# Transformer block: normalisation, forgetting attention, gated convolution mix, gated feed-forward layer

A Trainium2 kernel in Tile, and a series of changes to it. Each change is traced through the code, then its result is given.

Weights arrive in a fixed stream of chunks. `load` prefetches them, and `split` cuts each into an F32R high part on ScalarE (VectorE for the first chunks) and a low part on VectorE, with two slots each for tags `wh` and `wl`, so that `mm3` can form each product from three partial products whose matmuls are kept in program order. The attention loop runs scores, transposes and `attend` over 32 units, spreads the late projections between them through `fill`, and evacuates PSUM banks drawn from rings of one-slot tags. Gates, one half of the convolution and much of the feed-forward layer use a seven-product block scheme (`PROD`) whose operands include in-place block sums (of `xt` for the gates and the convolution) and weight forms made in DRAM by `make_forms`, with the DMA steps that are due issued at each `slot()`. Small jobs, most of them for VectorE and ScalarE, wait in the lists `later` and `behind`. Tile orders conflicting tile accesses, and `keep` and `after_split` add ordering within an engine.

## The inputs

The reference program's inputs, by name, type and shape:

~~~text
x: float32 [1, 512, 1024]
norm_mix_g: float32 [1, 1024]
w_in: float32 [1, 1024, 5128]
b_f: float32 [1, 8]
b_gate: float32 [1, 2048]
conv_mix_w: float32 [1, 3, 512]
w_out_conv: float32 [1, 512, 1024]
w_out_attn: float32 [1, 512, 1024]
w_o: float32 [1, 1024, 1024]
norm_ffn_g: float32 [1, 1024]
w_up: float32 [1, 1024, 5632]
conv_ffn_w: float32 [1, 3, 5632]
w_down: float32 [1, 2816, 1024]
norm_f_g: float32 [1024]
~~~

## The kernel

This version passes the check below. Parts that the changes do not touch are left out, as marked.

~~~python
from contextlib import ExitStack
import concourse.bass as bass
import concourse.tile as tile
from concourse import mybir
from concourse.masks import make_identity
from concourse._compat import with_exitstack
F32 = mybir.dt.float32
F32R = mybir.dt.float32r
AF = mybir.ActivationFunctionType
ALU = mybir.AluOpType
P = 128
D = 1024
S = 512
KB = D // P
NT = S // P
H = 8
HD = 64
CW = 512
FFN = 2816
NP = FFN // P
EPS = 1e-6
AHEAD = 3
LOOK = 7
NRAW = {"raw": AHEAD + 1, "rf": 4, "rg": 2}
NWARM = 8
NPP = 4
NCT = 5
BIG = 1e30
PADL, PADR = 16, 120
QK = 48
G1, G2, GF, BG, CM, CF, BF = 0, 8, 16, 24, 40, 52, 184
ME, MO = 185, 186
NV = 187
VW = 4 * HD + H
VB = 4 * HD
VOFF = 64
PADW = {"h": 32, "l": 16}
PHASES = ((0, 12), (12, NP))
NG = 42
NF = 7
STEPS = (
# ... lines 42 to 46 left out
GJ = 0
GATES = tuple(((j, q), (j, q + 1)) for j in range(GJ, KB) for q in (0, 2))
CB = (1,)
CONV = tuple(((c, q), (c, q + 1)) for c in CB for q in (0, 2))
PLAIN = [(m, k) for m in (6, 7) for k in range(*PHASES[1])]
PCUTS = (0, 8, 12, 20)
SUP = ((1, 2, 5), (14, 17))
XF = (26, 0)
UPD = tuple(tuple(((j, q), (j, q + 1)) for j in js for q in (0, 2)) for js in SUP)
DOUBLES = CONV + GATES + UPD[0] + STEPS[0] + UPD[1] + STEPS[1]
NU = [len(CONV + GATES), len(CONV + GATES + UPD[0] + STEPS[0])]
ND = [NU[i] + len(UPD[i]) for i in range(2)]
GROUPS = {"gate": (2, 5, (0, 2, 5, 9, 13, 17, 21, 25, 29)), "up0": (2, 4, 1), "up1": (2, 4, 1), 0: (2, (0, 3, 14, 18, 22, 26), 1), 1: (2, 3, 1)}
@with_exitstack
def block_kernel(ctx, tc, xT, vecs, xv, win, wmix, wo, wup, wst, wdp, outT):
    nc = tc.nc
    PSUM = bass.MemoryType.PSUM
    cp = ctx.enter_context(tc.tile_pool(name="cp", bufs=1))
    wp = ctx.enter_context(tc.tile_pool(name="wp", bufs=2))
    ps = ctx.enter_context(tc.tile_pool(name="ps", bufs=1, space=PSUM))
    def keep(ins):
        return tc.keep_in_program_order(ins)
    def bank(i, name):
        return ps.tile([P, S], F32, tag=f"b{i}", name=name)
    def ring(*ids):
        st = [0]
        def f(name):
            st[0] += 1
            return bank(ids[(st[0] - 1) % len(ids)], name)
        return f
    vec = cp.tile([P, NV], F32, tag="vec", name="vec")
    def col(i):
        return vec[:, i : i + 1]
    ident = cp.tile([P, P], F32, tag="ident", name="ident")
    make_identity(nc, ident)
    ones = cp.tile([P, P], F32, tag="ones", name="ones")
    nc.vector.memset(ones, 1.0)
    onesr = cp.tile([P, P], F32R, tag="onesr", name="onesr")
    nc.vector.tensor_copy(onesr, ones)
    tbl = cp.tile([4 * H, 1], F32, tag="tbl", name="tbl")
# ... lines 87 to 90 left out
    def wi(i):
        return (f"in{i}", win[i], D)
# ... lines 93 to 98 left out
    def step_chunks(n):
        m = len(DOUBLES[n])
        return [(f"P{n}", wst[n, :, : 3 * m * P], 3 * m * P), (f"F{n}", n, 4 * m * P)]
# ... lines 102 to 127 left out
    held = dict.fromkeys(NRAW, 0)
    def after_split():
        st = ExitStack()
        for ins in order.values():
            st.enter_context(tc.issue_after(ins))
        return st
    def tag_of(k):
        return "raw" if stream[k][0][0] != "F" or k < k_mix else "rf" if k >= ff0 else "rg"
    def load(upto):
        for k in range(len(raws), min(upto, len(stream) - 1) + 1):
# ... lines 138 to 142 left out
            raw = pools[tag].tile([P, D], F32, tag=tag, name=f"raw_{nm}", bufs=NRAW[tag])
            keep(nc.sync.dma_start(raw[:, :ncol], made[src] if nm[0] == "F" else src))
            raws.append(raw[:, :ncol])
    dr = ctx.enter_context(tc.tile_pool(name="dr", bufs=1, space=bass.MemoryType.DRAM))
    made, todo_bg = {}, []
    def make_forms(n0, n1, key, start=0):
        size, step, shift = GROUPS[key]
        start += make_forms.slot
        cuts = [n0]
        for n in range(n0 + 1, n1 + 1):
            if n == n1 or n - cuts[-1] == size or len(DOUBLES[n]) != len(DOUBLES[cuts[-1]]):
                cuts.append(n)
        for g, (a, b) in enumerate(zip(cuts, cuts[1:])):
            m = len(DOUBLES[a]) * P
            f = dr.tile([P, b - a, 4 * m], F32, tag=f"f{a}", name=f"f{a}")
            w = wst[a:b].rearrange("n p c -> p n c")
            x0, x1, x2 = w[:, :, 3 * m : 5 * m], w[:, :, 5 * m : 7 * m], w[:, :, 7 * m : 8 * m]
            for n in range(a, b):
                made[n] = f[:, n - a, :]
            def put(dst, src):
                return lambda: keep(nc.sync.dma_start(dst, src))
            def add(dst, src):
                def f():
                    with tc.issue_after(make_forms.add) if make_forms.add is not None else ExitStack():
                        make_forms.add = keep(nc.gpsimd.dma_start(dst, src, accum_op=ALU.add)).ins
                return f
            f0, f1, f2 = f[:, :, : 2 * m], f[:, :, 2 * m : 3 * m], f[:, :, 3 * m :]
            ops = (put(f0, x0), add(f0, x1), put(f1, f[:, :, :m]), add(f1, x1[:, :, m:]), put(f2, f1), add(f2, x2))
            at = start + (shift * g if isinstance(shift, int) else shift[g])
            todo_bg.extend((at + (step * k if isinstance(step, int) else step[k]), op) for k, op in enumerate(ops))
        todo_bg.sort(key=lambda w: w[0])
    make_forms.slot = 0
    make_forms.add = None
    def slot():
        while todo_bg and todo_bg[0][0] <= make_forms.slot:
            todo_bg.pop(0)[1]()
        make_forms.slot += 1
    def run_later(k, us):
        n = 0
        while n < len(later):
            if later[n][0] <= k and later[n][1] <= us + 0.1:
                us -= later[n][1]
                with after_split():
                    later.pop(n)[3]()
            elif later[n][0] <= k:
                return
            else:
                n += 1
    def flush(banks=None):
        def wanted(w):
            return set(w[2]) & set(banks) if banks is not None else True
        while any(map(wanted, later)):
            n = next(n for n, w in enumerate(later) if banks is None or wanted(w) or w[0] < len(parts))
            with after_split():
                later.pop(n)[3]()
    def flush_only(tags):
        while n := [n for n, w in enumerate(later) if set(w[2]) & set(tags)]:
            with after_split():
                later.pop(n[0])[3]()
    def split(hl=None):
        k = len(parts)
        if k == len(stream):
            return
        nm, _, ncol = stream[k]
        load(k + LOOK)
        if hl is None:
            hl = []
            for x in "hl":
                if k == 0:
                    wp.tile([P, PADW[x]], F32, tag=f"pad{x}", name=f"pad_{x}")
                w0 = VOFF if k < KB else 0
                hl.append(wp.tile([P, D], F32R, tag=f"w{x}", name=f"w{x}_{nm}", bufs=2)[:, w0 : w0 + ncol])
        hi, lo = hl
        raw = raws[k]
        cuts = [(slice(0, ncol), raw)] if k else [(slice(VB, ncol), raw[0]), (slice(0, VB), raw[1])]
        if k == 1:
            keep(nc.vector.tensor_copy(hi, raw))
        elif k:
            ins = nc.scalar.activation(hi, raw, AF.Copy)
            order["hi"] = ins.ins
            if k < KB:
                keep(ins)
        for cs, r in cuts:
            if k == 0:
                keep(nc.vector.tensor_copy(hi[:, cs], r))
            ins = nc.vector.tensor_sub(lo[:, cs], r, hi.bitcast(F32)[:, cs])
            order["lo"] = ins.ins
            if k < KB:
                keep(ins)
        if k >= KB:
            held[tag_of(k)] -= 1
        parts.append((hi, lo))
        if any(("e",) in w[2] for w in later):
            run_later(k, {"u": 4.2, "P": 1.6, "F": 1.2}[nm[0]])
            return
        run_later(k, {"u": 1.7, "P": 1.6, "F": 0.75, "i": 3.0, "m": 3.0, "d": 0 if nm == "dp1" else 2.1}.get(nm[0], 3.5))
    def chunk(name, hl=None):
        k = chunk.n
        chunk.n += 1
        assert stream[k][0] == name
        if len(parts) == k:
            split(hl)
        return parts[k]
    chunk.n = 0
    def mm3(out, wh, wl, xh, xl, start, stop):
        n = out.shape[-1]
        cut = [slice(a, a + 2 * P) for a in range(0, n, 2 * P)] if n > 2 * P else [slice(0, n)]
        trio = ((wh, xh), (wl, xh), (wh, xl))
        for i, (w, x) in enumerate(trio):
            for c, cs in enumerate(cut):
                keep(nc.tensor.matmul(
                    out[:, cs], w, x[:, cs],
                    start=start and i == 0 and c == 0,
                    stop=stop and i == 2 and c == len(cut) - 1,
                ))
# ... lines 258 to 272 left out
    ex = cp.tile([P, 2 * NT], F32, tag="ex", name="ex")
# ... lines 274 to 276 left out
    def rstd_col(sums, n, bc, name, root=False):
# ... lines 278 to 284 left out
        ms = cp.tile([P, NT], F32, tag="ms", name=f"ms_{name}", bufs=2)
        if root:
            nc.scalar.activation(ms[:, :n], pc[:, :n], AF.Sqrt, scale=1.0 / D, bias=eps)
            rc = cp.tile([P, NT], F32, tag="rc", name=f"rc_{name}", bufs=2)
# ... lines 289 to 291 left out
        rc = cp.tile([P, NT], F32, tag="rc", name=f"rc_{name}", bufs=2)
# ... lines 293 to 318 left out
    def rstd_sb(pb, name):
        rb = cp.tile([P, S], F32, tag="rb", name=f"rb_{name}")
        nc.scalar.activation(rb, pb, AF.Copy)
        return rb
    ab = ExitStack()
    abp = ab.enter_context(tc.tile_pool(name="abp", bufs=1))
    abp.tile([P, PADL], F32, tag="pad", name="pad_ab")
    xgh = abp.tile([P, KB, S], F32R, tag="xgh", name="xgh")
    xgl = abp.tile([P, KB, S], F32R, tag="xgl", name="xgl")
    oth = abp.tile([P, 4, S], F32R, tag="oth", name="oth")
    otl = abp.tile([P, 4, S], F32R, tag="otl", name="otl")
    ych = abp.tile([P, 4, S], F32R, tag="ych", name="ych")
    ycl = abp.tile([P, 4, S], F32R, tag="ycl", name="ycl")
    yg = ExitStack()
    yp = yg.enter_context(tc.tile_pool(name="yp", bufs=1))
    xt = yp.tile([P, KB, S], F32, tag="xt", name="xt")
    xp0 = ctx.enter_context(tc.tile_pool(name="xp0", bufs=1, side="right"))
    def x_tiles(name):
        t = xp0.tile([P, 2 * KB * S + PADR], F32R, tag="x1hl", name=name)
        h, l = t[:, : KB * S], t[:, KB * S :]
        return h.rearrange("p (a b) -> p a b", b=S), l, l[:, : KB * S].rearrange("p (a b) -> p a b", b=S)
    xvt = xp0.tile([P, 2 * KB * S + PADR], F32, tag="x1hl", name="xv")
    QPOS = (0, 2, 1, 3)
    KOFF = 4 * S + QK
    at = ExitStack()
    ap = at.enter_context(tc.tile_pool(name="ap", bufs=1, side="right"))
    def ct(name):
        return ap.tile([P, S], F32, tag="ct", name=name, bufs=NCT)
    strip = ap.tile([P, S], F32, tag="strip", name="strip")
# ... lines 348 to 357 left out
    v2 = ap.tile([P, NT, 4, 2, 2, HD], F32R, tag="v2", name="v2")
    def pair_of(t, a):
        return t[:, a : a + 2 * S].rearrange("p (a b) -> p a b", b=S)
# ... lines 361 to 365 left out
    XA, XV = KB + VW, 2 * S + H
# ... lines 367 to 381 left out
    def square_x(kb):
# ... lines 383 to 385 left out
        sq = ap.tile([P, S], F32, tag="pp", name=f"sq{kb}", bufs=NPP)
        keep(nc.scalar.activation(sq, xs[kb], AF.Square))
        keep(nc.vector.tensor_add(ssq, ssq, sq))
    xq = xt.rearrange("p (q b) (h c) -> p q (b h) c", b=2, h=2)
    def x_sum(q, i):
        b11, b12, b21, b22 = (xq[:, q : q + 2, i, :] for i in range(4))
        if i < 2:
            a, b = ((b11, b11), (b12, b22))[i]
            keep(nc.vector.tensor_sub(a, b, b12))
        else:
            a, b = ((b22, b11), (b21, b22))[i - 2]
            keep(nc.vector.scalar_tensor_tensor(a, b, -1.0, a, op0=ALU.mult, op1=ALU.subtract))
# ... lines 398 to 400 left out
    for kb in range(KB):
# ... lines 402 to 405 left out
        def x_hi():
            for cs in cuts:
                keep(nc.scalar.activation(xgh[:, kb, cs], x[:, cs], AF.Copy, scale=g1[:, kb : kb + 1]))
# ... lines 409 to 422 left out
        for i in {KB - 3: (0,), KB - 2: (1,), KB - 1: (2, 3)}.get(kb, ()):
            x_sum(0, i)
        def vmm(t, x, w, start, stop, parts=(0, 1)):
            xk = x[:, kb, t * P : (t + 1) * P]
            if 0 in parts:
# ... lines 428 to 442 left out
        else:
            for t in range(NT):
                for i, (x, w) in enumerate(trio):
                    vmm(t, x, w, False, i == 2)
                if t == 0:
                    rc1 = rstd_col([ssq], NT, 6, "n1")
    def proj(idx, name, evac, bank, n=2):
        st = {}
        def part(i):
            if i == 0:
                st["w"] = chunk(f"in{idx}")
                st["p"] = bank(f"p_{name}")
            wh, wl = st["w"]
            for kb in range(KB * i // n, KB * (i + 1) // n):
                ks = slice(kb * P, (kb + 1) * P)
                mm3(st["p"], wh[:, ks], wl[:, ks], xgh[:, kb, :], xgl[:, kb, :], kb == 0, kb == KB - 1)
            if i == n - 1:
                while len(parts) < chunk.n + 2:
                    split()
                with after_split():
                    evac(st["p"])
        return [lambda i=i: part(i) for i in range(n)]
    xth, xtl_, xtl = x_tiles("xtq")
    QB = [xth[:, 2 * i : 2 * i + 2, :] for i in range(2)]
    KBt = [xth[:, 2 * i : 2 * i + 2, :] for i in (2, 3)]
    AUX = (HD, 0)
# ... lines 469 to 473 left out
    QT, KA = {}, {}
    def put_f(dst, f0, eng):
        eng.dma_start(dst.bitcast(F32), fr[f0 : f0 + H + 1 : H, :].bitcast(F32))
    def evac_qk(pr, isq):
        def f(p):
            nm = f"{'q' if isq else 'k'}{pr}"
            t = ct(f"t_{nm}")
            if isq:
                nc.vector.scalar_tensor_tensor(t, p, -(HD ** -0.5), rb1, op0=ALU.mult, op1=ALU.mult)
            else:
                nc.vector.tensor_mul(t, p, rb1)
            a = pair_of(xtl_, (pr % 2) * 2 * S + (0 if isq else KOFF))
            b = (QB if isq else KBt)[pr % 2]
            (QT if isq else KA)[pr] = a
            af = a.bitcast(F32)
            for e in range(2):
                own, other = slice(e * HD, (e + 1) * HD), slice((1 - e) * HD, (2 - e) * HD)
                second = (b[own, e, :], a[other, e, :])
                cp2, lo = second if isq else second[::-1]
                nc.scalar.activation(a[own, e, :], t[own, :], AF.Copy)
                nc.gpsimd.tensor_scalar(cp2, t[own, :], 1.0, 0.0, op0=ALU.mult, op1=ALU.add)
                nc.vector.tensor_sub(lo, t[own, :], af[own, e, :])
                f0 = 2 * pr + e + (2 * H if isq else 0)
                r = AUX[e] + (0 if isq else 2)
                put_f(b[r : r + 2, e, :], f0, nc.gpsimd if pr else nc.scalar if isq else nc.sync)
        return f
    def taps(u, z, w):
        nc.scalar.activation(u, z, AF.Copy, scale=col(w + 2))
        nc.vector.scalar_tensor_tensor(
            u[:, 1:], z[:, : S - 1], col(w + 1), u[:, 1:], op0=ALU.mult, op1=ALU.add
        )
        nc.vector.scalar_tensor_tensor(
            u[:, 2:], z[:, : S - 2], col(w), u[:, 2:], op0=ALU.mult, op1=ALU.add
        )
    cst, behind = {}, []
    def evac_cc(i):
        def f(p):
            cst[i] = ct(f"cc{i}")
            nc.vector.tensor_mul(cst[i], p, rb1)
        return f
    def evac_cin(i):
        def f(p):
            z, u = ct(f"z{i}"), ct(f"u{i}")
            nc.vector.tensor_mul(z, p, rb1)
            nc.gpsimd.tensor_mul(z, z, cst[i])
            cst[i] = u
            def u_rows():
                cst[i] = xt[:, CB.index(i // 2) * 2 + i % 2, :]
                nc.gpsimd.tensor_mul(cst[i], u, rb1)
            def tap():
                taps(u, z, CM + 3 * i)
                if i // 2 in CB:
                    behind.append(u_rows)
            behind.append(tap)
        return f
    def evac_cb(i):
        def f(p):
            y = ct(f"y{i}")
            nc.vector.tensor_mul(y, p, rb1)
            nc.gpsimd.tensor_mul(y, y, cst[i])
            behind.append(lambda: behind.append(lambda: split_y(i, y)))
        return f
    def split_y(i, y):
        nc.scalar.activation(ych[:, i, :], y, AF.Copy)
        nc.vector.tensor_sub(ycl[:, i, :], y, ych.bitcast(F32)[:, i, :])
    PT, PA = {}, {}
    KR = (HD + 4, P)
    def scores(pr, e, qb):
        n = (qb + 1) * P
        nn = max(n, 256)
        qs = slice(qb * P, (qb + 1) * P)
        s = bank_s(f"s{pr}{e}{qb}")
        keep(nc.tensor.matmul(s[:, :nn], QT[pr][:, e, qs], KA[pr][:, e, :nn], start=True, stop=False))
        keep(nc.tensor.matmul(
            s[:, :nn], QB[pr % 2][: KR[e], e, qs], KBt[pr % 2][: KR[e], e, :nn], start=False, stop=True
        ))
        m = ap.tile([P, 4], F32, tag="m", name=f"m{pr}{e}{qb}", bufs=6)
        nc.vector.tensor_tensor_reduce(
            s[:, :n], s[:, :n], strip[:, S - n :], 1.0, 3.0e38, ALU.add, ALU.min, m[:, 0:1]
        )
        pt = ap.tile([P, S], F32, tag="pp", name=f"pp{pr}{e}{qb}", bufs=NPP)
# ... lines 555 to 558 left out
        nc.vector.reciprocal(m[:, 2:3], m[:, 1:2])
        nc.gpsimd.tensor_scalar(pt[:, :n], pt[:, :n], m[:, 2:3], 0.0, op0=ALU.mult, op1=ALU.add)
        PA[pr, e, qb] = pt
    def transp(pr, e, qb):
        n = (qb + 1) * P
        half, r = qb // 2, qb % 2
        if r == 0:
            PT[pr, e, half] = [
                ap.tile([P, 2 * half + 2, 2 * P], F32R, tag=f"pt{x}{half}", name=f"pt{x}{pr}{e}{half}", bufs=2)
                for x in "hl"
            ]
        th, tl = PT[pr, e, half]
        pt = PA.pop((pr, e, qb))
        tp = bank_t(f"tp{pr}{e}{qb}")
        for kb in range(qb + 1):
            ks = slice(kb * P, (kb + 1) * P)
            keep(nc.tensor.transpose(tp[:, ks], pt[:, ks], ident))
        rs = slice(r * P, (r + 1) * P)
        src = tp[:, :n].rearrange("p (a b) -> p a b", b=P)
        nc.scalar.activation(th[:, : qb + 1, rs], src, AF.Copy)
        nc.vector.tensor_sub(tl[:, : qb + 1, rs], src, th.bitcast(F32)[:, : qb + 1, rs])
    def attend(pr, half):
        o = acc(f"o{pr}{half}")
        nk = 2 * half + 2
        for e in range(2):
            parts_ = PT.pop((pr, e, half))
            for i, x in enumerate(parts_):
                for kb in range(nk):
                    c0 = P if kb == nk - 1 else 0
                    w = v2[:, kb, pr, e, :, :].rearrange("p a b -> p (a b)")
                    keep(nc.tensor.matmul(
                        o[:, 2 * P * e + c0 : 2 * P * (e + 1)], w, x[:, kb, c0:],
                        start=e == 0 and kb == 0 and i == 0, stop=e == 1 and kb == nk - 1 and i == 1,
                    ))
        oc = ap.tile([P, 2 * P], F32, tag="oc", name=f"oc{pr}{half}")
        for e in range(2):
            own, other = slice(e * HD, (e + 1) * HD), slice((1 - e) * HD, (2 - e) * HD)
            cs = slice(2 * P * e, 2 * P * (e + 1))
            nc.scalar.activation(oc[own], o[other, cs], AF.Copy)
            nc.vector.tensor_add(oc[own], o[own, cs], oc[own])
        hs = slice(half * 2 * P, (half + 1) * 2 * P)
        nc.scalar.activation(oth[:, pr, hs], oc, AF.Copy)
        nc.vector.tensor_sub(otl[:, pr, hs], oc, oth.bitcast(F32)[:, pr, hs])
    def run_slots(fs):
        for f in fs:
            slot()
            f()
    split()
    split()
    fr = ap.tile([4 * H, S], F32R, tag="fr", name="fr")
    zn = ap.tile([P, NT, 4, H], F32, tag="zn", name="zn")
    for t in range(NT):
        src = pa[t][:, 4 * HD : VW].unsqueeze(1).to_broadcast([P, 4, H])
        nc.vector.tensor_scalar_mul(zn[:, t], src, rc1[:, t : t + 1])
    n = 4 * H
    bf, me, mo = vec[:n, BF : BF + 1], vec[:n, ME : ME + 1], vec[:n, MO : MO + 1]
    z, e, o = (ap.tile([n, S], F32, tag="pp", name=nm, bufs=NPP) for nm in ("fz", "fe", "fo"))
    def forget():
        nc.scalar.activation(e, pz[:n, :], AF.Abs, bias=bf)
        nc.scalar.activation(e, e, AF.Exp, scale=-1.0)
        nc.scalar.activation(e, e, AF.Ln, bias=1.0)
        nc.scalar.activation(tbl, e[:, :1], AF.Exp)
        keep(nc.vector.tensor_scalar(z, pz[:n, :], bf, 0.0, op0=ALU.add, op1=ALU.min))
        x_sum(2, 2)
        keep(nc.vector.tensor_sub(z, z, e))
        x_sum(2, 3)
        nc.gpsimd.memset(o, 1.0)
        nc.vector.tensor_tensor_scan(e, o, z, 0.0, op0=ALU.mult, op1=ALU.add)
    def forget_rows():
        hi = ap.tile([n, S], F32R, tag="ct", name="fh", bufs=NCT)
        nc.scalar.activation(hi, e, AF.Copy)
        nc.vector.tensor_sub(e, e, hi.bitcast(F32))
        nc.vector.tensor_scalar_mul(e, e, mo)
        nc.vector.scalar_tensor_tensor(fr, hi.bitcast(F32), me, e, op0=ALU.mult, op1=ALU.add)
    def evac_v(g, t):
        p = (pa, pb)[g][t]
        src = p[:, : 4 * HD].rearrange("p (a b c) -> p a b c", a=2, b=2)
        pr = slice(2 * g, 2 * g + 2)
        for e in range(2):
            nc.scalar.activation(v2[:, t, pr, e, e, :], src[:, :, e, :], AF.Copy, scale=rc1[:, t : t + 1])
            nc.vector.scalar_tensor_tensor(
                v2[:, t, pr, e, 1 - e, :], src[:, :, e, :], rc1[:, t : t + 1],
                v2.bitcast(F32)[:, t, pr, e, e, :], op0=ALU.mult, op1=ALU.subtract,
            )
    for t in (0, 1):
        evac_v(1, t)
    for t in range(NT):
        evac_v(0, t)
    for t in (2, 3):
        evac_v(1, t)
    for i in (0, 1):
        x_sum(2, i)
    st = []
    f0, f1 = proj(12, "q0", st.append, ring(7))
    slot()
    f0()
    slot()
    rb1 = rstd_sb(rstd_bc(rc1, NT, 6, "n1"), "n1")
    f1()
    pz = bank(4, "pz")
    for t in range(NT):
        keep(nc.tensor.transpose(
            pz[: 4 * H, t * P : (t + 1) * P], zn[:, t].rearrange("p a b -> p (a b)"), ident
        ))
    with after_split():
        forget()
    run_slots(proj(16, "k0", st.append, ring(6)))
    with after_split():
        forget_rows()
        evac_qk(0, True)(st[0])
        evac_qk(0, False)(st[1])
    run_slots(proj(13, "q1", evac_qk(1, True), ring(5)))
    run_slots(proj(17, "k1", evac_qk(1, False), ring(1)))
    acc, bank_s, bank_t = ring(0, 1, 7), ring(2, 3, 4), ring(5, 6)
    xqh, xql = (t.rearrange("p (q b) (h c) -> p q (b h) c", b=2, h=2) for t in (xth, xtl))
    halves_of = "p (h c) -> p h c"
    PROD = (
        (1, 0, 2, 0), (2, 1, 0, 0), (6, 2, 0, 1), (0, 6, 1, 0), (3, 3, 1, 1), (5, 4, 2, 1), (4, 5, 3, 0),
    )
    th = [slice(0, 2 * P), slice(2 * P, S)]
    def split_next():
        if len(parts) == chunk.n and stream[chunk.n][0] not in ("dp1", "dp2"):
            split()
    open_ = {}
    def seven(doubles, n0, sets, operand, done=None, of="q", tick=False):
        todo, wants = [], {}
        for n, d in enumerate(doubles):
            for kind in "PF":
                prods = []
                for s_, (i, q) in enumerate(d):
                    for f, g, b, h in PROD:
                        if (f < 3) == (kind == "P"):
                            wants.setdefault(f"{kind}{n0 + n}", []).append((of, q))
                            c = 3 * s_ + f if f < 3 else s_ + len(d) * (f - 3)
                            prods.append((c, i, operand(q, g), b, h))
                todo.append((f"{kind}{n0 + n}", prods))
        users = [{(i, b) for _, i, _, b, _ in prods} for _, prods in todo]
        for n, (name, prods) in enumerate(todo):
            if tick and name[0] == "P":
                slot()
            wh, wl = chunk(name)
            flush(wants[name])
            before = set().union(*users[:n])
            after = set().union(*users[n + 1 :])
            out = []
            for c, i, (xh, xl), b, h in prods:
                if i not in open_:
                    flush(sets[i])
                    open_[i] = [bank(x, f"dn{n0}{i}{x}") for x in sets[i]]
                cs = slice(c * P, (c + 1) * P)
                out.append((
                    open_[i][b][:, th[h]], (i, b), wh[:, cs], wl[:, cs], xh, xl,
                    (i, b) not in before, (i, b) not in after,
                ))
            passes(out, len(out))
            if name[0] == "F":
                for i in sorted({i for _, i, *_ in prods}):
                    if (i, 0) not in after:
                        done(i, open_.pop(i), sets[i])
            split_next()
    def mt(name):
        mt.n += 1
        return xt[:, (mt.n - 1) % KB, :]
    mt.n = 2 * len(CB)
    def x_split(q):
        def f():
            p = QPOS[q]
            nc.scalar.activation(xqh[:, p], xq[:, q], AF.Copy)
            nc.vector.tensor_sub(xql[:, p], xq[:, q], xqh.bitcast(F32)[:, p])
        return f
    def gate_form(q, g):
        if g < 3:
            kb, hs = (2 * q, 2 * q + 1, 2 * q + 1)[g], th[(0, 0, 1)[g]]
            return xgh[:, kb, hs], xgl[:, kb, hs]
        i = (0, 3, 1, 2)[g - 3]
        return xqh[:, QPOS[q], i], xql[:, QPOS[q], i]
    def gate_pair(j, gs, conv=False):
        def done(i, banks, ids):
            p23, p45, p16, p7 = banks[0], banks[1], banks[2], banks[3][:, th[0]]
            t = {}
            def z1():
                t["z"] = mt(f"gz{j}")
                nc.scalar.activation(t["z"][:, th[0]], p16[:, th[0]], AF.Copy)
                nc.vector.tensor_add(t["z"][:, th[1]], p16[:, th[1]], t["z"][:, th[0]])
            def m1():
                gs.append(mt(f"ga{j}"))
                nc.vector.tensor_add(gs[0], p23, t["z"])
            def u3():
                t["u"] = mt(f"gu{j}")[:, : 2 * P]
                nc.vector.tensor_add(t["u"], p7, t["z"][:, th[1]])
                nc.vector.tensor_add(gs[0][:, th[1]], p45[:, th[1]], gs[0][:, th[1]])
            def m2():
                gs.append(mt(f"gb{j}"))
                nc.vector.tensor_add(
                    gs[1].rearrange(halves_of, h=2), p45.rearrange(halves_of, h=2),
                    t["u"].unsqueeze(1).to_broadcast([P, 2, 2 * P]),
                )
            def fin(n):
                def y():
                    nc.vector.scalar_tensor_tensor(
                        gs[n], gs[n], (1.0, -1.0)[n], cst[2 * j + n], op0=ALU.mult, op1=ALU.mult
                    )
                    split_y(2 * j + n, gs[n])
                def f():
                    g = gs[n]
                    nc.vector.tensor_mul(g, g, rb1)
                    nc.scalar.activation(g, g, AF.Sigmoid, bias=col(BG + 8 * n + j), scale=(1.0, -1.0)[n])
                return y if conv else f
            for f, us, x in ((z1, 0.42, 2), (m1, 0.7, 0), (u3, 0.85, 3), (m2, 0.7, 1), (fin(0), 1.4 if conv else 0.7, None), (fin(1), 1.4 if conv else 0.7, None)):
                later.append((0, us, (("y", j),) if x is None else (ids[x],), f))
        return done
    GSETS = (7, 5, 2, 6)
    CSETS = ((3, 4, 0, 1),)
    fill = []
    for idx in late:
        kind, i = divmod(idx, 4)
        ev = (evac_cb(i), evac_cc(i), evac_cin(i), evac_qk(i, True), evac_qk(i, False))[kind]
        fill += proj(idx, f"in{idx}", ev, acc, KB)
    nf = len(fill)
    units = [(pr, e, qb) for pr in range(4) for hf in range(2) for qb in (2 * hf, 2 * hf + 1) for e in range(2)]
    LT, LA = 3, 5
    XS = (26, 29, 34, 36)
    n = len(units)
    for i in range(n + LA):
        due, behind[:] = behind[:], []
        slot()
        if i in XS:
            flush_only([("q", x) for x in range(4)])
            with after_split():
                x_split(XS.index(i))()
        if i < n:
            scores(*units[i])
        if i == n + 2:
            nc.scalar.activation(tbl, scores.sum[: 4 * H], AF.Sigmoid)
        while len(fill) * (n + LA - 1) > nf * max(n + LA - 2 - i, 0):
            fill.pop(0)()
        if 0 <= i - LT < n:
            transp(*units[i - LT])
        for f in due:
            with after_split():
                f()
        if 0 <= i - LA < n:
            pr, e, qb = units[i - LA]
            if e == 1 and qb % 2 == 1:
                attend(pr, qb // 2)
    while behind:
        with after_split():
            behind.pop(0)()
    assert not fill
    at.close()
    acc = ring(0, 1, 3, 4)
    xp = ctx.enter_context(tc.tile_pool(name="xp", bufs=1, side="right"))
    x1 = xp.tile([P, KB, S], F32, tag="x1", name="x1")
    hg = ExitStack()
    hp = hg.enter_context(tc.tile_pool(name="hp", bufs=1, side="right"))
    mh = hp.tile([P, KB, S], F32R, tag="mh", name="mh")
    ml = hp.tile([P, KB, S], F32R, tag="ml", name="ml")
    for i in range(2):
        hp.tile([P, S], F32, tag="sq", name=f"sq2_{i}_", bufs=2)
    mg = ExitStack()
    mp = mg.enter_context(tc.tile_pool(name="mp", bufs=1, side="right"))
    pools["rg"] = mp
    make_forms(NU[0], ND[0], "up0")
    for n, c in enumerate(CB):
        seven(CONV[2 * n : 2 * n + 2], 2 * n, {c: CSETS[n]}, gate_form, done=gate_pair(c, [], True))
    for j in range(KB):
        for _ in range(3):
            slot()
        if j in (4, 6):
            keep(nc.gpsimd.dma_start(x1[:, 2 * j - 8 : 2 * j - 4, :], xT[:, 2 * j - 8 : 2 * j - 4, :]))
        gs = []
        seven(GATES[2 * j : 2 * j + 2], len(CONV) + 2 * j, {j: GSETS}, gate_form, done=gate_pair(j, gs))
        wh, wl = chunk(f"mix{j}")
        if j == 0:
            flush([("y", c) for c in CB])
        yc, ya = acc(f"yc{j}"), acc(f"ya{j}")
        for pp, hh, ll, o in ((yc, ych, ycl, 0), (ya, oth, otl, 4)):
            for k in range(4):
                ks = slice((o + k) * P, (o + k + 1) * P)
                mm3(pp, wh[:, ks], wl[:, ks], hh[:, k, :], ll[:, k, :], k == 0, k == 3)
        split_next()
        flush()
        a, b = gs
        nc.vector.tensor_mul(a, a, yc)
        nc.vector.tensor_mul(b, b, ya)
        nc.gpsimd.tensor_add(a, a, b)
        nc.scalar.activation(mh[:, j, :], a, AF.Copy)
        nc.vector.tensor_sub(ml[:, j, :], a, mh.bitcast(F32)[:, j, :])
    assert not todo_bg
    mg.close()
    yg.close()
    ab.close()
    gx = ctx.enter_context(tc.tile_pool(name="gx", bufs=1))
    gx.tile([P, PADL], F32, tag="pad", name="pad_g")
    gh = gx.tile([P, NG, 2 * P], F32R, tag="gh", name="gh")
    gl = gx.tile([P, NG, 2 * P], F32R, tag="gl", name="gl")
    x1h, _, x1l = x_tiles("x1hl")
    acc = ring(0, 1, 5, 6, 3, 4, 2, 7)
    ssq2 = xp.tile([P, S], F32, tag="ssq", name="ssq2")
    def square_into(ssq, x, first, pool, name):
        if first:
            nc.scalar.activation(ssq, x, AF.Square)
        else:
            sq = pool.tile([P, S], F32, tag="sq", name=name, bufs=2)
            nc.scalar.activation(sq, x, AF.Square)
            nc.gpsimd.tensor_add(ssq, ssq, sq)
    def lead(names, xh, xl, mid=None, late=None):
        w = [chunk(n) for n in names]
        p = [acc(f"p_{n}") for n in names]
        def part(i, kbs):
            for kb in kbs:
                ks = slice(kb * P, (kb + 1) * P)
                mm3(p[i], w[i][0][:, ks], w[i][1][:, ks], xh[:, kb, :], xl[:, kb, :], kb == 0, kb == KB - 1)
# ... lines 872 to 894 left out
    ys = dr.tile([4, P, 4, 2 * P], F32, tag="ys", name="ys")
    def up_forms(q, ph):
        y = (gx if ph or q % 2 else hp).tile([P, 4, 2 * P], F32, tag="y", name=f"y{ph}{q}")
# ... lines 898 to 907 left out
        def sums():
            nc.vector.scalar_tensor_tensor(b22, b11, -1.0, b22, op0=ALU.mult, op1=ALU.subtract)
            nc.vector.scalar_tensor_tensor(b21, b22, -1.0, b21, op0=ALU.mult, op1=ALU.subtract)
# ... lines 911 to 948 left out
    fp = ctx.enter_context(tc.tile_pool(name="fp", bufs=1))
# ... lines 950 to 952 left out
        def f(name):
            f.last = st.pop(0)
            flush((f.last,))
            return bank(f.last, name)
        return f
    acc = turns(0, 1, *(2, 3, 4, 5) * 2, 6, 7, 0, 1, 2, 3, 4, 5)
    USETS = dict.fromkeys(SUP[1], (2, 3, 4, 5)) | {1: (2, 3, 4, 5), 2: (6, 7, 0, 1), 5: (6, 7, 0, 1)}
    ssq3 = xp.tile([P, S], F32, tag="ssq", name="ssq3")
    def place(ph, q):
        return (16, 24, 32, 0, 8)[q - PHASES[1][0] // 2] if ph else q * NF
    def up(j, ph, rb2, pu=None):
        uu = []
        def tap(i, z):
            u = fp.tile([P, S], F32, tag="fu", name=f"fu{j}{i}", bufs=3)
            taps(u, z, CF + 3 * (2 * j + i))
            uu.append(u)
# ... lines 969 to 978 left out
        for i in range(2):
# ... lines 980 to 986 left out
            def mul(i=i, p=p, z=z):
                z[0] = fp.tile([P, S], F32, tag="fz", name=f"fz{j}{i}", bufs=4)
                nc.vector.tensor_mul(z[0], p, rb2)
# ... lines 990 to 997 left out
    def merge(ph, j, banks, ids, rb2, tap, uu):
        p23, p45, p16, p7 = banks[0], banks[1], banks[2], banks[3][:, th[0]]
        t, gs = {}, []
        def tile_of(nm):
            return fp.tile([P, S], F32, tag="fz", name=f"{nm}{j}", bufs=4)
        def z1():
            t["z"] = tile_of("uz")
            nc.scalar.activation(t["z"][:, th[0]], p16[:, th[0]], AF.Copy)
            nc.vector.tensor_add(t["z"][:, th[1]], p16[:, th[1]], t["z"][:, th[0]])
        def m1():
            gs.append(tile_of("ua"))
            nc.vector.tensor_add(gs[0], p23, t["z"])
        def u3():
            t["u"] = tile_of("uu")[:, : 2 * P]
            nc.vector.tensor_add(t["u"], p7, t["z"][:, th[1]])
            nc.vector.tensor_add(gs[0][:, th[1]], p45[:, th[1]], gs[0][:, th[1]])
        def m2():
            gs.append(tile_of("ub"))
            nc.vector.tensor_add(
                gs[1].rearrange(halves_of, h=2), p45.rearrange(halves_of, h=2),
                t["u"].unsqueeze(1).to_broadcast([P, 2, 2 * P]),
            )
        def fin(n):
            def f():
                g = gs[n]
                nc.vector.scalar_tensor_tensor(g, g, (1.0, -1.0)[n], rb2, op0=ALU.mult, op1=ALU.mult)
            return f
# ... lines 1025 to 1032 left out
    def glu(ph, j, uu):
# ... lines 1034 to 1038 left out
        if j % 2 == 0:
            ge = glu.even = fp.tile([P, 2, 2 * P], F32, tag="ge", name=f"ge{q}", bufs=2)
# ... lines 1041 to 1043 left out
        def sums():
            flush_only([("q", x) for x in range(q)])
            go = fp.tile([P, 6, 2 * P], F32, tag="gr", name=f"go{q}")
            def mul(eng):
                return eng.tensor_mul(go[:, 0:2, :], a.rearrange(halves_of, h=2), b.rearrange(halves_of, h=2))
# ... lines 1049 to 1054 left out
            def t13():
                nc.vector.tensor_sub(t1, b11, b12)
                nc.vector.tensor_sub(t3, b22, b12)
            def t24():
                nc.vector.scalar_tensor_tensor(t2, t1, -1.0, b22, op0=ALU.mult, op1=ALU.subtract)
                nc.vector.scalar_tensor_tensor(t4, t2, -1.0, b21, op0=ALU.mult, op1=ALU.subtract)
            def hl(src, gs):
                def f():
                    nc.scalar.activation(gh[:, gs, :], src, AF.Copy)
                    nc.vector.tensor_sub(gl[:, gs, :], src, gh.bitcast(F32)[:, gs, :])
                return f
# ... lines 1066 to 1077 left out
    def combine(ph, i, banks, ids):
# ... lines 1079 to 1081 left out
        def z1():
            t["z"] = fp.tile([P, S], F32, tag="fz", name=f"cz{ph}{i}", bufs=4)
            nc.scalar.activation(t["z"][:, th[0]], p16[:, th[0]], AF.Copy)
            nc.vector.tensor_add(t["z"][:, th[1]], p16[:, th[1]], t["z"][:, th[0]])
        def a1():
            nc.vector.tensor_add(m1, p23, m1)
        def u3():
            t["u"] = fp.tile([P, S], F32, tag="fz", name=f"cu{ph}{i}", bufs=4)[:, : 2 * P]
            nc.vector.tensor_add(t["u"], p7, t["z"][:, th[1]])
            nc.vector.tensor_add(m1[:, th[1]], p45[:, th[1]], m1[:, th[1]])
        def a2():
            nc.vector.tensor_sub(m2, m2, p45)
        def a3():
            nc.vector.tensor_add(m1, m1, t["z"])
        def a4():
            m2h = m2.rearrange(halves_of, h=2)
            nc.vector.tensor_sub(m2h, m2h, t["u"].unsqueeze(1).to_broadcast([P, 2, 2 * P]))
# ... lines 1099 to 1104 left out
    def final_square(m):
# ... lines 1106 to 1109 left out
        else:
            sq = fp.tile([P, S], F32, tag="fu", name=f"sq3_{m}", bufs=3)
# ... lines 1112 to 1115 left out
    X, Y = (6, 7, 0, 1), (2, 3, 4, 5)
# ... lines 1117 to 1124 left out
                def mid():
                    nrm["d"] = [t[:, 0:2, :].rearrange("p a b -> p (a b)") for t in (gh, gl)]
                    rstd_diag(rstd_col([ssq2], NT, 6, "n2"), *nrm["d"])
                def late():
                    nrm["b"] = rstd_sb(rstd_rows(*nrm["d"], 7, "n2"), "n2")
# ... lines 1130 to 1140 left out
    where = {}
    def fetch(c, hl=None):
        a, b = PCUTS[c], PCUTS[c + 1]
        w = chunk(f"dp{c}", hl)
        for n, mk in enumerate(PLAIN[a:b]):
            where[mk] = [x[:, n * P : (n + 1) * P] for x in w]
    SLOT = ((0, NF), (1, 2))
    FIN_OUT = (
# ... lines 1149 to 1152 left out
    def plain(m, t, ks, p, opens, closes):
        for k in ks:
            wh, wl = where[m, k]
            g = place(1, k // 2) + SLOT[k % 2][t]
            mm3(p, wh, wl, gh[:, g, :], gl[:, g, :], opens and k == kall[0], closes and k == kall[-1])
    m6 = KB - 2
    fetch(0)
    wx = fp.tile([P, 6, 2 * P], F32R, tag="gr", name="wx").rearrange("p a b -> p (a b)")
# ... lines 1161 to 1165 left out
    def plain7(m, t, ks):
        plain(m6 + m, t, ks, pd[t][m], m == 0 or t == 1, m == 1 or t == 1)
    identr = fp.tile([P, P], F32R, tag="identr", name="identr")
    nc.scalar.activation(identr, ident, AF.Copy)
    y_last = x1[:, KB - 1, halves[1]]
    yhl = fp.tile([P, 2, 2 * P], F32R, tag="fz", name="yhl", bufs=4)
    nc.scalar.activation(yhl[:, 0, :], y_last, AF.Copy)
    nc.vector.tensor_sub(yhl[:, 1, :], y_last, yhl.bitcast(F32)[:, 0, :])
    def fin_sum(t, m):
        y = x1[:, m6 + m, halves[t]]
        if t == m == 1:
            sq = fp.tile([P, S], F32, tag="fu", name=f"sq3_{m}{t}", bufs=3)[:, : S // 2]
# ... lines 1178 to 1181 left out
        sq = fp.tile([P, S], F32, tag="fu", name=f"sq3_{m}{t}", bufs=3)[:, : S // 2]
# ... lines 1183 to 1185 left out
    def fin_add(t, sqs):
        s_ = ssq3[:, halves[t]]
        nc.vector.tensor_add(s_, s_, sqs[0])
        if t == 0:
            nc.vector.tensor_add(s_, s_, sqs[1])
    def fin_col(t, sqs):
        s_ = ssq3[:, halves[t]]
        return rstd_col([s_, *sqs], 2, 3 + t, f"n3{t}", root=True)
    def fin_out(t, rc):
        hs = halves[t]
        pb = rstd_bc(rc, 2, (1, 5)[t], f"n3{t}")[:, : S // 2]
        if t:
            rbs = cp.tile([P, S], F32, tag="rb", name="rbs")[:, : S // 2]
            nc.scalar.activation(rbs, rstd_bc(rc, 2, 3, "n3c")[:, : S // 2], AF.Copy)
        for g, (a, b, eng) in enumerate(FIN_OUT[t]):
            tag, bufs = (("fz", 4), ("fu", 3))[g % 2]
            y = x1[:, a:b, hs]
            if b - a <= 2:
                y = fp.tile([P, S], F32, tag=tag, name=f"y{t}{a}", bufs=bufs)[:, : (b - a) * S // 2]
# ... lines 1205 to 1210 left out
    def warm_on(n):
        for i in range(n):
            keep(nc.tensor.matmul(warm_to, gh[:, i, :P], gl[:, i, :], start=True, stop=True))
# ... lines 1214 to 1230 left out
_INS = ["xT", "vecs", "xv", "win", "wmix", "wo", "wup", "wst", "wdp"]
_OUTS = [((P, 2, KB, S // 2), "float32")]
# ... lines 1233 to 1236 left out
    def cols(v):
        return v.reshape(-1, P).T
    def taps(w):
        return w.reshape(3, -1, P).transpose(2, 1, 0)
    def blocks(w):
        k, n = w.shape
        return w.reshape(k // P, P, n // P, P).transpose(2, 1, 0, 3).reshape(n // P, P, k)
# ... lines 1244 to 1278 left out
        def pick(*which):
            return [w4[2 * i + m, :, 2 * q + k] for i, q in d for m, k in which]
# ... lines 1281 to 1298 left out
def kernel(**inputs):
# ... lines 1300 to 1307 left out
    for name in _INS:
        a = _np.ascontiguousarray(laid[name])
        arrays[f"in_{name}_dram"] = a
        args.append(nc.dram_tensor(f"in_{name}_dram", a.shape, _mybir.dt.from_np(a.dtype), kind="ExternalInput").ap())
    for i, (shape, dtype) in enumerate(_OUTS):
        dt = _mybir.dt.from_np(_np.dtype(dtype))
        args.append(nc.dram_tensor(f"out_{i}_dram", shape, dt, kind="ExternalOutput").ap())
# ... lines 1315 to 1320 left out
~~~

## The check

Each version is built for the chip and then run in the instruction-level simulator with its race detector on. The run must end, and the outputs must be finite and agree with the reference within bounds. A version can fail by a data race (a PSUM bank conflict among them), a semaphore race, a deadlock, NaN or inf, wrong values, a read of memory that it has not written, or a refusal by the build. The simulator fills memory that was never written with NaN and refuses most reads of bytes that still belong to an earlier tile. Tile gives a tile its slot at its first write; tiles of one tag take their slots in the order in which the code first writes them, while other ready work may be reordered; a deadlock over slots is found when the kernel is built.

## Change 1, to the kernel above

~~~diff
--- before.py
+++ after.py
@@ -618,10 +618,8 @@
         nc.scalar.activation(e, e, AF.Exp, scale=-1.0)
         nc.scalar.activation(e, e, AF.Ln, bias=1.0)
         nc.scalar.activation(tbl, e[:, :1], AF.Exp)
-        keep(nc.vector.tensor_scalar(z, pz[:n, :], bf, 0.0, op0=ALU.add, op1=ALU.min))
-        x_sum(2, 2)
-        keep(nc.vector.tensor_sub(z, z, e))
-        x_sum(2, 3)
+        nc.vector.tensor_scalar(z, pz[:n, :], bf, 0.0, op0=ALU.add, op1=ALU.min)
+        nc.vector.tensor_sub(z, z, e)
         nc.gpsimd.memset(o, 1.0)
         nc.vector.tensor_tensor_scan(e, o, z, 0.0, op0=ALU.mult, op1=ALU.add)
     def forget_rows():
@@ -646,8 +644,7 @@
         evac_v(0, t)
     for t in (2, 3):
         evac_v(1, t)
-    for i in (0, 1):
-        x_sum(2, i)
+    make_forms(0, len(GATES), "gate")
     st = []
     f0, f1 = proj(12, "q0", st.append, ring(7))
     slot()
@@ -667,9 +664,25 @@
         forget_rows()
         evac_qk(0, True)(st[0])
         evac_qk(0, False)(st[1])
-    run_slots(proj(13, "q1", evac_qk(1, True), ring(5)))
+    run_slots(proj(13, "q1", evac_qk(1, True), ring(0)))
     run_slots(proj(17, "k1", evac_qk(1, False), ring(1)))
-    acc, bank_s, bank_t = ring(0, 1, 7), ring(2, 3, 4), ring(5, 6)
+    acc, bank_s, bank_t = ring(2, 0, 1), ring(3, 4), ring(5, 6)
+    xq = xt.rearrange("p (q b) (h c) -> p q (b h) c", b=2, h=2)
+    def x_sums(qs):
+        b11, b12, b21, b22 = (xq[:, qs, i, :] for i in range(4))
+        def f():
+            nc.vector.tensor_sub(b11, b11, b12)
+            nc.vector.tensor_sub(b12, b22, b12)
+        def g():
+            nc.vector.scalar_tensor_tensor(b22, b11, -1.0, b22, op0=ALU.mult, op1=ALU.subtract)
+            nc.vector.scalar_tensor_tensor(b21, b22, -1.0, b21, op0=ALU.mult, op1=ALU.subtract)
+        return f, g
+    k = len(parts) + 2
+    for q in (0, 2):
+        f, g = x_sums(slice(q, q + 2))
+        later.append((k + 2, 1.4, (("q", q),), f))
+        later.append((k + 3, 1.5, (("q", q),), g))
+        k += 4
     xqh, xql = (t.rearrange("p (q b) (h c) -> p q (b h) c", b=2, h=2) for t in (xth, xtl))
     halves_of = "p (h c) -> p h c"
     PROD = (
~~~

The change drops the four `x_sum(2, i)` calls, queues `x_sums` for pairs 0 and 2 in `later`, adds a `make_forms(0, len(GATES), "gate")` call after the `evac_v` loops, and reassigns PSUM banks. Two things are to be checked: whether every block of `xt` is combined exactly once before `x_split` reads it, and whether `made` holds one complete form for every double of `CONV + GATES`.

`xq` divides the eight blocks of `xt` into four indices, and both `x_sum(q, i)` and `x_sums(slice(q, q + 2))` rewrite indices `q` and `q + 1` in place. The `kb` loop still has `for i in {KB - 3: (0,), KB - 2: (1,), KB - 1: (2, 3)}.get(kb, ()):` with `x_sum(0, i)` under it. The new queue then applies all four steps for `q` 0 and 2, and `flush_only` at iteration 26 issues what is left of them ahead of `x_split`. Indices 2 and 3 are combined once, indices 0 and 1 twice.

One pass leaves b11 - b12 and b22 - b12. The second `nc.vector.tensor_sub(b11, b11, b12)` turns these into b11 - b22. `x_split` copies such blocks to `xqh` and `xql`, and `gate_form` hands them to four of the seven products.

The added `make_forms` call covers doubles 0 to 15 of 18. Its six ops build each form from `wst` alone, so it states the same numbers again; it sets no entry for 16 and 17. The gates and the convolution block are computed from wrong operands.

Verdict: it gives wrong values.

Result: the version gave wrong values.

~~~text
output 0 (1, 512, 1024): relative error 1.120e+00 (under 2e-2 is asked for); farthest at (0, 404, 631): 16.29590606689453 for -28.92511558532715
~~~

## Change 2, to the kernel above

This one passes the check and is taken as given; some later changes start from it.

~~~diff
--- before.py
+++ after.py
@@ -457,11 +457,17 @@
                 ks = slice(kb * P, (kb + 1) * P)
                 mm3(st["p"], wh[:, ks], wl[:, ks], xgh[:, kb, :], xgl[:, kb, :], kb == 0, kb == KB - 1)
             if i == n - 1:
-                while len(parts) < chunk.n + 2:
-                    split()
-                with after_split():
-                    evac(st["p"])
+                def end(want=chunk.n + 2):
+                    while len(parts) < want:
+                        split()
+                    with after_split():
+                        evac(st["p"])
+                if proj.tail is None:
+                    end()
+                else:
+                    proj.tail.append(end)
         return [lambda i=i: part(i) for i in range(n)]
+    proj.tail = None
     xth, xtl_, xtl = x_tiles("xtq")
     QB = [xth[:, 2 * i : 2 * i + 2, :] for i in range(2)]
     KBt = [xth[:, 2 * i : 2 * i + 2, :] for i in (2, 3)]
@@ -513,7 +519,7 @@
         return f
     def evac_cin(i):
         def f(p):
-            z, u = ct(f"z{i}"), ct(f"u{i}")
+            z, u = (ct(f"z{i}"), ct(f"u{i}")) if i < 3 else (xt[:, 2, :], xt[:, 3, :])
             nc.vector.tensor_mul(z, p, rb1)
             nc.gpsimd.tensor_mul(z, z, cst[i])
             cst[i] = u
@@ -523,8 +529,11 @@
             def tap():
                 taps(u, z, CM + 3 * i)
                 if i // 2 in CB:
-                    behind.append(u_rows)
-            behind.append(tap)
+                    u_rows() if i == 3 else behind.append(u_rows)
+            if i < 3:
+                behind.append(tap)
+            else:
+                later.append((k_mix - 8, 1.5, (("u", i),), tap))
         return f
     def evac_cb(i):
         def f(p):
@@ -576,7 +585,8 @@
         rs = slice(r * P, (r + 1) * P)
         src = tp[:, :n].rearrange("p (a b) -> p a b", b=P)
         nc.scalar.activation(th[:, : qb + 1, rs], src, AF.Copy)
-        nc.vector.tensor_sub(tl[:, : qb + 1, rs], src, th.bitcast(F32)[:, : qb + 1, rs])
+        transp.last = nc.vector.tensor_sub(tl[:, : qb + 1, rs], src, th.bitcast(F32)[:, : qb + 1, rs]).ins
+    transp.last = None
     def attend(pr, half):
         o = acc(f"o{pr}{half}")
         nk = 2 * half + 2
@@ -764,11 +774,11 @@
                     nc.vector.tensor_mul(g, g, rb1)
                     nc.scalar.activation(g, g, AF.Sigmoid, bias=col(BG + 8 * n + j), scale=(1.0, -1.0)[n])
                 return y if conv else f
-            for f, us, x in ((z1, 0.42, 2), (m1, 0.7, 0), (u3, 0.85, 3), (m2, 0.7, 1), (fin(0), 1.4 if conv else 0.7, None), (fin(1), 1.4 if conv else 0.7, None)):
+            for f, us, x in ((z1, 0.42, 2), (m1, 0.7, 0), (u3, 0.85, 3), (m2, 0.7, 1), (fin(0), 0.75 if conv else 0.7, None), (fin(1), 0.75 if conv else 0.7, None)):
                 later.append((0, us, (("y", j),) if x is None else (ids[x],), f))
         return done
-    GSETS = (7, 5, 2, 6)
-    CSETS = ((3, 4, 0, 1),)
+    GSETS = (0, 1, 6, 7)
+    CSETS = ((3, 4, 2, 5),)
     fill = []
     for idx in late:
         kind, i = divmod(idx, 4)
@@ -779,6 +789,7 @@
     LT, LA = 3, 5
     XS = (26, 29, 34, 36)
     n = len(units)
+    proj.tail = []
     for i in range(n + LA):
         due, behind[:] = behind[:], []
         slot()
@@ -794,6 +805,9 @@
             fill.pop(0)()
         if 0 <= i - LT < n:
             transp(*units[i - LT])
+        while proj.tail:
+            with tc.issue_after(transp.last) if transp.last is not None else ExitStack():
+                proj.tail.pop(0)()
         for f in due:
             with after_split():
                 f()
@@ -806,7 +820,7 @@
             behind.pop(0)()
     assert not fill
     at.close()
-    acc = ring(0, 1, 3, 4)
+    acc = ring(2, 3, 4, 5)
     xp = ctx.enter_context(tc.tile_pool(name="xp", bufs=1, side="right"))
     x1 = xp.tile([P, KB, S], F32, tag="x1", name="x1")
     hg = ExitStack()
@@ -829,10 +843,10 @@
         gs = []
         seven(GATES[2 * j : 2 * j + 2], len(CONV) + 2 * j, {j: GSETS}, gate_form, done=gate_pair(j, gs))
         wh, wl = chunk(f"mix{j}")
-        if j == 0:
-            flush([("y", c) for c in CB])
         yc, ya = acc(f"yc{j}"), acc(f"ya{j}")
-        for pp, hh, ll, o in ((yc, ych, ycl, 0), (ya, oth, otl, 4)):
+        for pp, hh, ll, o in ((ya, oth, otl, 4), (yc, ych, ycl, 0)):
+            if j == o == 0:
+                flush([("y", c) for c in CB])
             for k in range(4):
                 ks = slice((o + k) * P, (o + k + 1) * P)
                 mm3(pp, wh[:, ks], wl[:, ks], hh[:, k, :], ll[:, k, :], k == 0, k == 3)
~~~

## Change 3, to the kernel above

~~~diff
--- before.py
+++ after.py
@@ -56,7 +56,7 @@
 DOUBLES = CONV + GATES + UPD[0] + STEPS[0] + UPD[1] + STEPS[1]
 NU = [len(CONV + GATES), len(CONV + GATES + UPD[0] + STEPS[0])]
 ND = [NU[i] + len(UPD[i]) for i in range(2)]
-GROUPS = {"gate": (2, 5, (0, 2, 5, 9, 13, 17, 21, 25, 29)), "up0": (2, 4, 1), "up1": (2, 4, 1), 0: (2, (0, 3, 14, 18, 22, 26), 1), 1: (2, 3, 1)}
+GROUPS = {"gate": (2, 4, 3), "up0": (2, 4, 1), "up1": (2, 4, 1), 0: (2, (0, 3, 14, 18, 22, 26), 1), 1: (2, 3, 1)}
 @with_exitstack
 def block_kernel(ctx, tc, xT, vecs, xv, win, wmix, wo, wup, wst, wdp, outT):
     nc = tc.nc
@@ -168,8 +168,7 @@
                 return f
             f0, f1, f2 = f[:, :, : 2 * m], f[:, :, 2 * m : 3 * m], f[:, :, 3 * m :]
             ops = (put(f0, x0), add(f0, x1), put(f1, f[:, :, :m]), add(f1, x1[:, :, m:]), put(f2, f1), add(f2, x2))
-            at = start + (shift * g if isinstance(shift, int) else shift[g])
-            todo_bg.extend((at + (step * k if isinstance(step, int) else step[k]), op) for k, op in enumerate(ops))
+            todo_bg.extend((start + (step * k if isinstance(step, int) else step[k]) + shift * g, op) for k, op in enumerate(ops))
         todo_bg.sort(key=lambda w: w[0])
     make_forms.slot = 0
     make_forms.add = None
@@ -531,7 +530,7 @@
             y = ct(f"y{i}")
             nc.vector.tensor_mul(y, p, rb1)
             nc.gpsimd.tensor_mul(y, y, cst[i])
-            behind.append(lambda: behind.append(lambda: split_y(i, y)))
+            behind.append(lambda: split_y(i, y))
         return f
     def split_y(i, y):
         nc.scalar.activation(ych[:, i, :], y, AF.Copy)
@@ -755,9 +754,7 @@
                 )
             def fin(n):
                 def y():
-                    nc.vector.scalar_tensor_tensor(
-                        gs[n], gs[n], (1.0, -1.0)[n], cst[2 * j + n], op0=ALU.mult, op1=ALU.mult
-                    )
+                    nc.vector.tensor_mul(gs[n], gs[n], cst[2 * j + n])
                     split_y(2 * j + n, gs[n])
                 def f():
                     g = gs[n]
@@ -804,7 +801,7 @@
     while behind:
         with after_split():
             behind.pop(0)()
-    assert not fill
+    assert not fill and not todo_bg
     at.close()
     acc = ring(0, 1, 3, 4)
     xp = ctx.enter_context(tc.tile_pool(name="xp", bufs=1, side="right"))
~~~

The change gives the `"gate"` forms a uniform schedule, runs `split_y` one `behind` step sooner, multiplies by `cst` without a sign in `y()`, and asserts an empty `todo_bg` after the attention loop. Two things are to be checked: whether `todo_bg` has been emptied when that assert runs, and whether `gs[1]` reaches `split_y` with the sign that the convolution output needs.

`GROUPS["gate"]` is `(2, 4, 3)`: two doubles to a group, six ops four slots apart, groups three slots apart. The eighteen doubles of `CONV + GATES` make nine groups, so the last op stands 3 * 8 + 4 * 5 = 44 slots after the call. The projections `q0`, `k0`, `q1` and `k1` make 8 `slot()` calls and the attention loop makes 37. For forms queued ahead of them, the 45th call runs with the counter at 44 or more, so that op is popped by then and the assert finds an empty list.

`gate_pair(c, [], True)` runs with `c` equal to 1, so `fin(0)` fills block 2 of `ych` and `fin(1)` block 3. `m2` builds `gs[1]` from `p45` and `t["u"]`. The gate branch reads that same sum with `scale=(1.0, -1.0)[n]`, and `merge` multiplies it by `(1.0, -1.0)[n]`: the sum is the negative of the output.

`y()` now multiplies `gs[n]` by `cst[2 * j + n]` alone, and `u_rows` puts no sign into `cst[3]`. Block 3 reaches `split_y` negated, and every `yc` sums it with the wrong sign.

Verdict: it gives wrong values.

Result: the version gave wrong values.

~~~text
output 0 (1, 512, 1024): relative error 1.166e+00 (under 2e-2 is asked for); farthest at (0, 272, 766): -21.31157684326172 for 24.936161041259766
~~~

## Change 4, on top of change 2

~~~diff
--- before.py
+++ after.py
@@ -457,8 +457,8 @@
                 ks = slice(kb * P, (kb + 1) * P)
                 mm3(st["p"], wh[:, ks], wl[:, ks], xgh[:, kb, :], xgl[:, kb, :], kb == 0, kb == KB - 1)
             if i == n - 1:
-                def end(want=chunk.n + 2):
-                    while len(parts) < want:
+                def end():
+                    while len(parts) < chunk.n + 2:
                         split()
                     with after_split():
                         evac(st["p"])
@@ -585,8 +585,7 @@
         rs = slice(r * P, (r + 1) * P)
         src = tp[:, :n].rearrange("p (a b) -> p a b", b=P)
         nc.scalar.activation(th[:, : qb + 1, rs], src, AF.Copy)
-        transp.last = nc.vector.tensor_sub(tl[:, : qb + 1, rs], src, th.bitcast(F32)[:, : qb + 1, rs]).ins
-    transp.last = None
+        nc.vector.tensor_sub(tl[:, : qb + 1, rs], src, th.bitcast(F32)[:, : qb + 1, rs])
     def attend(pr, half):
         o = acc(f"o{pr}{half}")
         nk = 2 * half + 2
@@ -806,8 +805,7 @@
         if 0 <= i - LT < n:
             transp(*units[i - LT])
         while proj.tail:
-            with tc.issue_after(transp.last) if transp.last is not None else ExitStack():
-                proj.tail.pop(0)()
+            proj.tail.pop(0)()
         for f in due:
             with after_split():
                 f()
~~~

The change makes `end` read `chunk.n` when it runs rather than when it is defined, and drops the `issue_after(transp.last)` edge around the `proj.tail` calls. Two things are to be checked: whether each `wh` or `wl` slot that `end` refills belongs to a chunk whose matmuls are all already issued, and whether evacuations read their `acc` bank before its reuse without that edge.

Of twenty projections four run early and two are left to `CONV`, so fourteen are late and `fill` holds 112 parts. Iteration 15 pops parts 47, 48 and 49. Part 47 finishes the sixth late projection and appends `end`; part 48 calls `chunk` for the seventh and raises `chunk.n`. When `end` then reads `chunk.n + 2`, it splits the ninth chunk. Tag `wh` has two slots: the eighth chunk, already split, holds one, and the seventh holds the other until part 55.

`evac` of the sixth projection stands under `after_split()`, so its VectorE read of the bank goes behind the ninth chunk's `lo` subtraction, which reads the `hi` still waiting for a slot.

The ring `(0, 1, 7)` gives bank 0 to draw 7, the sixth projection, and to draw 10, `attend(1, 0)` in iteration 16. The bank is not overwritten early; `attend` waits for that `evac`. `keep` holds parts 53 to 55 behind `attend`. So `attend` waits for `evac`, `evac` for the ninth split, the split for the seventh chunk's slot, and that slot for matmuls behind `attend`.

Verdict: it deadlocks.

Result: the version deadlocked.

~~~text
DeadlockException: Deadlock detected!
Tile wh_in9_1478 (needed by I-1480, InstActivation from kernel.py::221) is waiting for a slot of tag 'wh' of pool 'wp' (bufs=2); all of that tag's slots are held by wh_in15_1326, wh_in19_1332.
Tile raw_in7_1694 (needed by I-1695, InstDMACopy from kernel.py::144) is waiting for a slot of tag 'raw' of pool 'wp' (bufs=4); all of that tag's slots are held by raw_in10_1476, raw_in1_1324, raw_in6_1330, raw_in9_1103.
Tile o10_1520 (needed by I-1521, InstMatmult from kernel.py::598) is waiting for a slot of tag 'b0' of pool 'ps' (bufs=1); all of that tag's slots are held by p_in5_1311.
If the tiles on a line above must be live at the same time, raise bufs= for their tag or give some of them another tag.
  line 1327, in kernel: with _tile.TileContext(nc) as tc:
~~~

## Change 5, on top of change 2

~~~diff
--- before.py
+++ after.py
@@ -592,10 +592,10 @@
         nk = 2 * half + 2
         for e in range(2):
             parts_ = PT.pop((pr, e, half))
-            for i, x in enumerate(parts_):
-                for kb in range(nk):
-                    c0 = P if kb == nk - 1 else 0
-                    w = v2[:, kb, pr, e, :, :].rearrange("p a b -> p (a b)")
+            for kb in range(nk):
+                c0 = P if kb == nk - 1 else 0
+                w = v2[:, kb, pr, e, :, :].rearrange("p a b -> p (a b)")
+                for i, x in enumerate(parts_):
                     keep(nc.tensor.matmul(
                         o[:, 2 * P * e + c0 : 2 * P * (e + 1)], w, x[:, kb, c0:],
                         start=e == 0 and kb == 0 and i == 0, stop=e == 1 and kb == nk - 1 and i == 1,
@@ -628,10 +628,8 @@
         nc.scalar.activation(e, e, AF.Exp, scale=-1.0)
         nc.scalar.activation(e, e, AF.Ln, bias=1.0)
         nc.scalar.activation(tbl, e[:, :1], AF.Exp)
-        keep(nc.vector.tensor_scalar(z, pz[:n, :], bf, 0.0, op0=ALU.add, op1=ALU.min))
-        x_sum(2, 2)
-        keep(nc.vector.tensor_sub(z, z, e))
-        x_sum(2, 3)
+        nc.vector.tensor_scalar(z, pz[:n, :], bf, 0.0, op0=ALU.add, op1=ALU.min)
+        nc.vector.tensor_sub(z, z, e)
         nc.gpsimd.memset(o, 1.0)
         nc.vector.tensor_tensor_scan(e, o, z, 0.0, op0=ALU.mult, op1=ALU.add)
     def forget_rows():
@@ -656,8 +654,7 @@
         evac_v(0, t)
     for t in (2, 3):
         evac_v(1, t)
-    for i in (0, 1):
-        x_sum(2, i)
+    make_forms(0, len(GATES), "gate")
     st = []
     f0, f1 = proj(12, "q0", st.append, ring(7))
     slot()
@@ -677,9 +674,25 @@
         forget_rows()
         evac_qk(0, True)(st[0])
         evac_qk(0, False)(st[1])
-    run_slots(proj(13, "q1", evac_qk(1, True), ring(5)))
+    run_slots(proj(13, "q1", evac_qk(1, True), ring(0)))
     run_slots(proj(17, "k1", evac_qk(1, False), ring(1)))
-    acc, bank_s, bank_t = ring(0, 1, 7), ring(2, 3, 4), ring(5, 6)
+    acc, bank_s, bank_t = ring(2, 0, 1), ring(3, 4), ring(5, 6)
+    xq = xt.rearrange("p (q b) (h c) -> p q (b h) c", b=2, h=2)
+    def x_sums(qs):
+        b11, b12, b21, b22 = (xq[:, qs, i, :] for i in range(4))
+        def f():
+            nc.vector.tensor_sub(b11, b11, b12)
+            nc.vector.tensor_sub(b12, b22, b12)
+        def g():
+            nc.vector.scalar_tensor_tensor(b22, b11, -1.0, b22, op0=ALU.mult, op1=ALU.subtract)
+            nc.vector.scalar_tensor_tensor(b21, b22, -1.0, b21, op0=ALU.mult, op1=ALU.subtract)
+        return f, g
+    k = len(parts) + 2
+    for q in (0, 2):
+        f, g = x_sums(slice(q, q + 2))
+        later.append((k + 2, 1.4, (("q", q),), f))
+        later.append((k + 3, 1.5, (("q", q),), g))
+        k += 4
     xqh, xql = (t.rearrange("p (q b) (h c) -> p q (b h) c", b=2, h=2) for t in (xth, xtl))
     halves_of = "p (h c) -> p h c"
     PROD = (
~~~

The change swaps the two inner loops of `attend`, replaces the `x_sum(2, i)` calls with `x_sums` queued in `later` for pairs 0 and 2, adds a `"gate"` `make_forms` call, and reassigns banks. Two things are to be checked: whether `made` holds one complete form for every double of `CONV + GATES`, and whether every block of `xt` is combined exactly once before `x_split`.

`GROUPS["gate"]` lists nine shifts, for eighteen doubles taken in twos, while the added call runs from 0 to `len(GATES)`, which is 16. Its ops set f0 to x0 plus x1, f1 to a part of f0 plus a part of x1, and f2 to f1 plus x2, all from `wst`. Entries 0 to 15 of `made` therefore name forms with the numbers their doubles call for; entries 16 and 17 are not set by this call. No operand is altered here. The swapped loops of `attend` keep `start` on the first matmul and `stop` on the last.

`x_sum(0, i)` is still called in the `kb` loop for `i` 0 to 3, which combines indices 0 and 1 of `xq`. The queue holds `x_sums` for `q` 0 and 2, and `flush_only` at iteration 26 has both issued before the first `x_split`.

Indices 2 and 3 get one pass, indices 0 and 1 get two. With b11 - b12 and b22 - b12 in place, the second pass makes b11 into b11 - b22. `xqh` and `xql` carry these blocks into the gate and convolution products, and the output is wrong.

Verdict: it gives wrong values.

Result: the version gave wrong values.

~~~text
output 0 (1, 512, 1024): relative error 1.120e+00 (under 2e-2 is asked for); farthest at (0, 404, 631): 16.295907974243164 for -28.92511558532715
~~~

## Change 6, on top of change 2

~~~diff
--- before.py
+++ after.py
@@ -585,8 +585,7 @@
         rs = slice(r * P, (r + 1) * P)
         src = tp[:, :n].rearrange("p (a b) -> p a b", b=P)
         nc.scalar.activation(th[:, : qb + 1, rs], src, AF.Copy)
-        transp.last = nc.vector.tensor_sub(tl[:, : qb + 1, rs], src, th.bitcast(F32)[:, : qb + 1, rs]).ins
-    transp.last = None
+        nc.vector.tensor_sub(tl[:, : qb + 1, rs], src, th.bitcast(F32)[:, : qb + 1, rs])
     def attend(pr, half):
         o = acc(f"o{pr}{half}")
         nk = 2 * half + 2
@@ -806,8 +805,7 @@
         if 0 <= i - LT < n:
             transp(*units[i - LT])
         while proj.tail:
-            with tc.issue_after(transp.last) if transp.last is not None else ExitStack():
-                proj.tail.pop(0)()
+            proj.tail.pop(0)()
         for f in due:
             with after_split():
                 f()
~~~

The change removes `transp.last` and the `issue_after` edge that placed the `proj.tail` calls behind the latest `transp` subtraction. Two things are to be checked: whether the splits and evacuations in `end` obtain their `wh`, `wl` and `ct` slots without a circular wait when that edge is absent, and whether each `acc` bank is read by `evac` before it is written again.

`def end(want=chunk.n + 2)` fixes its bound in a projection's last part. For chunk c that bound is c + 3, so `end` splits no further than c + 2. Tags `wh` and `wl` have two slots: c + 1 holds one, and c + 2 takes that of c, whose matmuls all stand ahead of `end` in the code. The next projection's first part finds c + 1 in `parts` and splits nothing. Each slot wait points backwards.

`transp.last` was a VectorE subtraction that reads `src` and writes `tl`; it touches no `wh`, `wl` or `ct` tile. The first writes of `ct` still follow the list order of the `evac` calls. Dropping the edge takes waits away and adds none, so it can close no circle.

`acc` is `ring(0, 1, 7)` with one slot per tag, and a bank returns at the third draw after its own. `end` runs in the iteration of the last part, after at most two further draws since the projection's own, one for an `attend` and one for the next projection, both on other banks. The next tile of that bank gets its slot only after the VectorE read in `evac`, which waits for the projection's own matmuls, the split of c + 2 and, where it writes one, a `ct` slot, as it did with the edge.

Verdict: it passes the check.

Result: the version passed the check.
